# A change to a kernel

A Trainium2 kernel in raw Bass. Each change is traced through the code before it is run; then its result is given, and at the end why.

## The inputs

From the reference program:

~~~python
D_MODEL = 1024
BATCH = 1
SEQ = 1024
DEPTH = 1
MIX_WIDTH = D_MODEL
SB_HEADS = 8
SB_HEAD_DIM = 64
SB_WIDTH = SB_HEADS * SB_HEAD_DIM
SB_SCALE = SB_HEAD_DIM ** -0.5
MLA_HEADS = 4
QK_NOPE = 128
QK_ROPE = 64
V_DIM = 128
Q_LORA = 256
KV_LORA = 128
MLA_WIDTH = MLA_HEADS * V_DIM
MLA_SCALE = (QK_NOPE + QK_ROPE) ** -0.5
ROPE_BASE = 10000.0
IN_COLS = 3 * SB_WIDTH + Q_LORA + KV_LORA + QK_ROPE
D_FF = 4 * D_MODEL
BLOCK_Q = 128
NORM_EPS = 1e-6
_first_inputs = first_inputs
_narrow_inputs = first_inputs
DEPTH_2 = 2
BLOCK = 128
HEAD_DIM = 64
N_HEADS_FOX = 16
N_HEADS_DIL = 16
WIDTH_FOX = N_HEADS_FOX * HEAD_DIM
WIDTH_DIL = N_HEADS_DIL * HEAD_DIM
DIL_PATTERNS = ((128, 1), (512, 4), (2048, 16))
N_HEADS_RET = 4
RET_QK_DIM = 256
RET_V_DIM = 512
RET_CHUNK = 128
ROT_BASE = 10000.0
EPS = 1e-6
NEG = -1e30
N_EVEN = (DEPTH_2 + 1) // 2
N_ODD = DEPTH_2 // 2
EVEN_IN = 4 * WIDTH_FOX + N_HEADS_FOX + 4 * WIDTH_DIL
EVEN_MIX = WIDTH_FOX + WIDTH_DIL
f32 = jnp.float32
def setup_inputs(seed=0):
    out = dict(first_inputs(seed))
    for name, value in second_inputs(seed + 1).items():
        if name != "x":
            out[name + "_2"] = value
    return out
def setup_inputs(seed=0):
    import zlib
    import numpy as np
    out = dict(_drawn_inputs(seed))
    spreads = {}
    factors = {'even_norm_2': 8.0, 'even_b_f_2': 3.947, 'odd_norm_2': 64.0, 'final_norm_2': 7.38}
    for name, (base, spread) in spreads.items():
        noise = np.random.default_rng([zlib.crc32(name.encode()), seed]).standard_normal(out[name].shape)
        drawn = base * np.exp(spread * noise) if base else spread * noise
        out[name] = __import__('jax').numpy.asarray(drawn.astype(out[name].dtype))
    for name, factor in factors.items():
        out[name] = (out[name] * factor).astype(out[name].dtype)
    return out
~~~

## The kernel

This version passes the check below. Parts that the changes do not touch are left out, as marked.

~~~python
from contextlib import ExitStack
import numpy as np
import concourse.bass as bass
from concourse import mybir
ALU = mybir.AluOpType
ACT = mybir.ActivationFunctionType
F32 = mybir.dt.float32
FR = mybir.dt.float32r
BF16 = mybir.dt.bfloat16
I32 = mybir.dt.int32
P = 128
SEQ = 1024
D = 1024
KT = D // P
TT = SEQ // P
# ... lines 16 to 20 left out
MLA_HEADS, NOPE, ROPE, V_DIM = 4, 128, 64, 128
# ... lines 22 to 29 left out
RET_HEADS, RET_QK, RET_V = 4, 256, 512
# ... lines 31 to 42 left out
        self.sem = sem
        self.base = 0
    def at(self, v):
        return v + self.base
    def close(self, counts):
        self.base += counts
# ... lines 49 to 56 left out
    half = RET_QK // 2
# ... lines 58 to 73 left out
def program(nc, x, positions, attn_norm_g, w_in, q_a_norm_g, w_q_b, kv_a_norm_g, w_kv_b, sb_out_norm_g,
# ... lines 75 to 84 left out
    ps = top.enter_context(nc.psum_tensor("ps", [P, 8, HALF], F32))
# ... lines 86 to 150 left out
    part_done = sem("part_done")
# ... lines 152 to 169 left out
    block_done = sem("block_done")
    combined = sem("combined")
    copied = sem("copied")
    half_hi = sem("half_hi")
    half_ready = sem("half_ready")
    half_free = sem("half_free")
    half_sum = sem("half_sum")
    quarter_step = sem("quarter_step")
    quarter_sum = sem("quarter_sum")
    quarter_hi = sem("quarter_hi")
    quarter_ready = sem("quarter_ready")
    H = nc.dram_tensor("scratch_h", [SEQ, D], F32).ap()
    OM = nc.dram_tensor("scratch_o", [SEQ, D], F32).ap()
# ... lines 183 to 186 left out
    UH = sb0("u_hi", [P, KT, SEQ], FR)
    UL = sb0("u_lo", [P, KT, SEQ], FR)
# ... lines 189 to 193 left out
    R = sb0("roots_spread", [P, SEQ])
# ... lines 195 to 262 left out
    def turn_norm_stage(stage, segments, hi, lo, src=None, resident=None, save=None, ahead=None, opening=True,
# ... lines 264 to 269 left out
        GROUPS = (range(0, TT // 2), range(TT // 2, TT))
        GT_ = TT // 2
# ... lines 272 to 285 left out
        def bank(n):
# ... lines 287 to 491 left out
        for half in range(2):
# ... lines 493 to 580 left out
    def w_split(pool, w, it, per, u, loads=1, fresh=False, narrow=0):
# ... lines 582 to 595 left out
    def w_close(w, rounds, per, opening=True):
# ... lines 597 to 601 left out
    def w_load_all(sp, w, rounds, per, unit, ahead, loaded=0):
# ... lines 603 to 613 left out
    def w_split_all(pool, w, rounds, per, ahead, narrow=0):
# ... lines 615 to 628 left out
    def product(dst, lhs, rhs, first, last, opens=False, frees=False, onto=False):
        (lh, ll), (rh, rl) = lhs, rhs
        ins = nc.tensor.matmul(dst, lh, rh, start=first, stop=False, skip_group_check=onto)
        if opens:
            ins.then_inc(w_used.sem, 1)
        if frees:
            ins.then_inc(half_free.sem, 1)
        nc.tensor.matmul(dst, lh, rl, start=False, stop=False, skip_group_check=onto)
        return nc.tensor.matmul(dst, ll, rh, start=False, stop=last, skip_group_check=onto)
# ... lines 638 to 640 left out
    def dense_unit(w, u, dst, half, opens=False):
# ... lines 642 to 686 left out
    SUMS_AT = slice(3 * P, 3 * P + LATENTS * TT)
    def stick_stage(stage, rounds, weight, bases, w, low_units, latent_units, X, KR, CH, CL, PIECES_OF):
# ... lines 689 to 714 left out
        O = ps[:, 6, :]
# ... lines 716 to 780 left out
        with block:
# ... lines 782 to 846 left out
            def _(pe):
# ... lines 848 to 866 left out
                def scores(long, c):
# ... lines 868 to 873 left out
                    before = c - 2 if long else c - 1
# ... lines 875 to 948 left out
            def _(act):
# ... lines 950 to 1001 left out
                def store(p):
                    act.wait_ge(head_out.sem, head_out.at(4 * p + 4))
                    to = OM.rearrange("(t p) d -> p t d", p=P)[:, :, p * P:(p + 1) * P]
# ... lines 1005 to 1054 left out
            def _(dve):
# ... lines 1056 to 1065 left out
                def later(long, c):
# ... lines 1067 to 1072 left out
                    before = c - 2 if long else c - 1
# ... lines 1074 to 1180 left out
    def even_stage(stage, kinds, rounds, weight, bases, b_f, w, after, X):
# ... lines 1182 to 1191 left out
        GROUPS = 4
        HALF_TILES = TT // 2
# ... lines 1194 to 1214 left out
        S = [ps[:, 0:2, :].rearrange("p b c -> p (b c)"), ps[:, 2:4, :].rearrange("p b c -> p (b c)")]
        T = [ps[:, 4, :], ps[:, 5, :]]
        O = ps[:, 6, :]
        HALF_BANK = (7, 1, 3, 7, 7, 1, 3, 7)
        ND = 8
        steps = [(g, j) for g in range(GROUPS) for j in range((g % 2 + 1) * HALF_TILES)]
# ... lines 1221 to 1260 left out
        with block:
# ... lines 1262 to 1298 left out
            def _(pool):
# ... lines 1300 to 1303 left out
                def split(pair, u):
                    s = u % w.slots
                    pool.wait_ge(w_raw[s].sem, w_raw[s].at((pair * 2 + u // 2 + 1) * 16))
                    pool.wait_ge(dense_done.sem, dense_done.at(ND * pair + 2 * u - 2))
                    pool.sem_inc(w_go.sem, 1)
                    nc.gpsimd.tensor_copy(w.hi[:, s, :], w.raw[:, s, :]).then_inc(w_hi.sem, 1)
                    pool.wait_ge(w_hi.sem, w_hi.at(pair * per + u + 1))
                    nc.gpsimd.tensor_tensor(w.lo[:, s, :], w.raw[:, s, :], w.hi[:, s, :].bitcast(F32),
                                            ALU.subtract).then_inc(w_lo.sem, 1)
# ... lines 1313 to 1319 left out
                def split_ahead(u):
# ... lines 1321 to 1324 left out
                    nc.gpsimd.tensor_tensor(w.lo[:, u, :], w.raw[:, u, :], w.hi[:, u, :].bitcast(F32),
                                            ALU.subtract).then_inc(w_lo.sem, 1)
# ... lines 1327 to 1351 left out
                nc.gpsimd.tensor_tensor(f_lo, f_raw.rearrange("p (b c) -> p b c", c=HALF), f_hi.bitcast(F32),
                                        ALU.subtract).then_inc(forget_w.sem, 1)
# ... lines 1354 to 1361 left out
            def _(pe):
# ... lines 1363 to 1442 left out
                def attend(kind, nxt, it, left):
                    for n in range(NP):
# ... lines 1445 to 1457 left out
                        for e in eighths_at(n) if nxt else ():
                            half = e // 4
                            if e % 4 == 0:
                                if HALF_BANK[half] == 7:
                                    before = {0: 0, 3: 1, 4: 4, 7: 5}[half]
                                    pe.wait_ge(dense_out.sem, dense_out.at(ND * (it + 1) + before))
# ... lines 1464 to 1513 left out
            def _(act):
# ... lines 1515 to 1518 left out
                def split_of(pair, hh, i):
                    src, dst = ((QN, QHL), (KN, KHH), (KN, KHH))[i]
                    out_rows = main(1 - hh) if i == 2 else main(hh)
                    nc.scalar.activation(dst[out_rows, hh, :], src[main(hh), :], ACT.Copy).then_inc(split_hi.sem, 1)
                def v_hi(pair, g, bank):
# ... lines 1524 to 1529 left out
                    nc.scalar.activation(VS1[:, at, SB_DIM:P], rows[:, :, SB_DIM:P], ACT.Copy).then_inc(v_out_act.sem, 1)
# ... lines 1531 to 1553 left out
                def normal(pair, g, i):
# ... lines 1555 to 1557 left out
                    nc.scalar.activation(z, z, ACT.Copy, scale=inv[:, s:s + 1]).then_inc(normed.sem, 1)
# ... lines 1559 to 1565 left out
                def part_out(pair, g):
# ... lines 1567 to 1569 left out
                    nc.scalar.activation(part[main(hh), :], O[main(1 - hh), :], ACT.Copy).then_inc(part_done.sem, 1)
# ... lines 1571 to 1648 left out
            def _(dve):
# ... lines 1650 to 1663 left out
                def gate(pair, i):
                    if i == 0:
                        dve.wait_ge(gate_exp.sem, gate_exp.at(4 * pair + 3))
                        nc.vector.scalar_tensor_tensor(out=GE[:], in0=GN[:], scalar=0.0, in1=GE[:], op0=ALU.min,
                                                       op1=ALU.subtract).then_inc(gate_step.sem, 1)
# ... lines 1669 to 1682 left out
                def v_lo(pair, g, bank):
# ... lines 1684 to 1688 left out
                    nc.vector.tensor_tensor(VS1[:, at, 0:SB_DIM], rows[:, :, SB_DIM:P],
                                            VS1[:, at, SB_DIM:P].bitcast(F32), ALU.subtract).then_inc(v_out_dve.sem, 1)
# ... lines 1691 to 1720 left out
                def whole_out(pair, g):
# ... lines 1722 to 1725 left out
                    dve.wait_ge(part_done.sem, part_done.at(GROUPS * pair + g + 1))
# ... lines 1727 to 1869 left out
    def heads_stage(stage, C, CH, CL, rope_w, nope_w, kv_raw, kv_w, KR, RC, RS, QR, TR, QN, KN, QRP, KRH, KRL, V):
# ... lines 1871 to 1890 left out
        for it in range(2):
# ... lines 1892 to 1900 left out
        SPREAD, SUMS = 5, ps[:, 4, SUMS_AT]
        def wait_taken(engine, n):
# ... lines 1903 to 1907 left out
            else:
                engine.wait_ge(part_done.sem, part_done.at(ON_DVE.index(n) + 1))
# ... lines 1910 to 1912 left out
        with block:
            @block.gpsimd
            def _(pool):
# ... lines 1916 to 1919 left out
                nc.gpsimd.tensor_tensor(kv_w[1], kv_raw, kv_w[0].bitcast(F32), ALU.subtract).then_inc(w_lo.sem, 1)
# ... lines 1921 to 1954 left out
            def _(act):
# ... lines 1956 to 1960 left out
                nc.scalar.activation(KRH, KR[:], ACT.Copy).then_inc(split_hi.sem, 1)
# ... lines 1962 to 1990 left out
            def _(dve):
                dve.wait_ge(stats_done.sem, stats_done.at(LATENTS))
                nc.vector.tensor_scalar(q[:, 0:TT], SUMS[:, 0:TT], 1.0 / Q_LORA, EPS, ALU.mult, ALU.add)                    .then_inc(step_dve.sem, 1)
# ... lines 1994 to 2039 left out
                nc.vector.tensor_tensor(KRL, KR[:], KRH.bitcast(F32), ALU.subtract).then_inc(split_lo.sem, 1)
                for n in ON_DVE:
# ... lines 2042 to 2045 left out
                    nc.vector.tensor_tensor(KN[:, j, at], ps[:, n % BANKS, :], R[:, at], ALU.mult)\
                        .then_inc(part_done.sem, 1)
# ... lines 2048 to 2062 left out
    def latent_stage(stage, QN, KN, QRP, KRH, KRL, V, rows, x, g_sb, bias):
# ... lines 2064 to 2078 left out
        O = [ps[:, 5, :], ps[:, 6, :]]
# ... lines 2080 to 2115 left out
        with block:
# ... lines 2117 to 2124 left out
            def _(pe):
                def scores(long, c):
                    before = c - 1
                    if before >= 0:
                        pe.wait_ge(scores_taken.sem, scores_taken.at(index(long, before) + 1))
# ... lines 2130 to 2149 left out
                def weigh(h):
# ... lines 2151 to 2155 left out
                    to = O[c % 2][:, 0:V_DIM] if long else O[c % 2][:, V_DIM:2 * V_DIM]
# ... lines 2157 to 2183 left out
            def _(act):
# ... lines 2185 to 2204 left out
                def hi_of(t):
                    act.wait_ge(turned.sem, turned.at(t + 1))
                    nc.scalar.activation(UH[:, 0:W // P, t * P:t * P + P], TURN.rearrange("p (k c) -> p k c", c=P),
                                         ACT.Copy).then_inc(hi_done.sem, 1)
# ... lines 2209 to 2228 left out
            def _(dve):
# ... lines 2230 to 2268 left out
                def lo_of(t):
                    dve.wait_ge(hi_done.sem, hi_done.at(t + 1))
                    at = (slice(None), slice(0, W // P), slice(t * P, t * P + P))
                    nc.vector.tensor_tensor(UL[at], TURN.rearrange("p (k c) -> p k c", c=P), UH[at].bitcast(F32),
                                            ALU.subtract).then_inc(lo_done.sem, 1)
# ... lines 2274 to 2330 left out
    def rows_hi(act, buffers, k):
        act.wait_ge(y_raw[k % 2].sem, y_raw[k % 2].at(16 * (k // 2 + 1)))
        nc.scalar.activation(UH[:, k, :], buffers[k % 2], ACT.Copy).then_inc(rows_hi_done.sem, 1)
# ... lines 2334 to 2350 left out
        at = slice(k % 2 * HALF, k % 2 * HALF + HALF)
        rows = slice(t * P, t * P + P)
        product(ps[:, t, :], (UH[:, k, rows], UL[:, k, rows]), (w.hi[:, k // 2, at], w.lo[:, k // 2, at]), k == 0, False)
    def split_following(pool, w, u, own, used, narrow=False):
# ... lines 2355 to 2357 left out
        if used:
            pool.wait_ge(w_used.sem, w_used.at(used))
# ... lines 2360 to 2365 left out
        nc.gpsimd.tensor_tensor(lo, raw, hi.bitcast(F32), ALU.subtract).then_inc(w_lo.sem, 1)
    def out_stage(stage, ktiles, weight, residual, X, from_dram, w, ahead, before_loads=None, squared=False, save=None,
# ... lines 2368 to 2386 left out
        with block:
# ... lines 2388 to 2418 left out
            def _(pe):
                def late(t, k, opens):
                    s, kk = k // 2 % w.slots, k % 2
                    rhs = (w.hi[:, s, kk * HALF:(kk + 1) * HALF], w.lo[:, s, kk * HALF:(kk + 1) * HALF])
                    yh, yl = y(k)
# ... lines 2424 to 2441 left out
                for it in range(2):
                    for u in range(per - 2 if it and final is not None else per):
                        w_arrived(pe, w, it, per, u)
                        for kk in range(2):
# ... lines 2446 to 2451 left out
                            for t in ts:
                                if k == 0:
                                    pe.wait_ge(added.sem, added.at(TT * it + t + 1))
                                yh, yl = y(k)
# ... lines 2456 to 2465 left out
            def _(act):
# ... lines 2467 to 2472 left out
                if from_dram:
                    y_load(READY)
                    for k in range(READY, ktiles):
# ... lines 2476 to 2478 left out
                        nc.scalar.activation(y(k)[0], yraw[:, k % 2, :], ACT.Copy).then_inc(hi_done.sem, 1)
# ... lines 2480 to 2583 left out
    def mlp_stage(stage, up, down, h, w, save, first_gain, following):
        ctx = ExitStack()
        sb = allocator(ctx, stage)
        GT_ = 4
        PAIRS_ = GT_ // 2
        rounds = D_FF // (GT_ * P)
        per = 2 * GT_
# ... lines 2591 to 2596 left out
        EH = sb("sums_hi", [P, 3, KT // 2, HALF], FR)
        EL = sb("sums_lo", [P, 3, KT // 2, HALF], FR)
        XH = sb("hid_hi", [P, GT_, SEQ], FR)
        XL = sb("hid_lo", [P, GT_, SEQ], FR)
# ... lines 2601 to 2603 left out
        w_sum = sb("w_sum", [P, HALF])
        C = (R[:, 0:HALF], R[:, HALF:SEQ], third[:])
        unit = mlp_unit(up, down)
        H0, H1, HK = slice(0, HALF), slice(HALF, SEQ), KT // 2
        B11 = [(UH[:, k, H0], UL[:, k, H0]) for k in range(HK)]
# ... lines 2609 to 2626 stand in the diff
        def half_at(it, i):
            return i if it == 0 else FIRST_HALVES + (it - 1) * EACH + i
        def down_at(it, half, k):
            return half_at(it, (per if it == 0 else 7 * PAIRS_) + GT_ * half + k)
        def place(j):
            it = 0 if j < FIRST_HALVES else 1 + (j - FIRST_HALVES) // EACH
            return (j + min(it, 5)) % 7
        def slot(j):
            n = place(j)
            if n >= 4:
                return more_hi[:, n - 4, :], more_lo[:, n - 4, :]
            at = slice(n % 2 * HALF, n % 2 * HALF + HALF)
# ... lines 2639 to 2658 stand in the diff
            return 8 * it + 4 * (k // 2) + HID.index((k % 2, half)) + 1
        block = nc.Block()
        with block:
            @block.sync
            def _(sp):
# ... lines 2664 to 2672 left out
                sp.wait_ge(block_done.sem, block_done.at(done_before(rounds)))
# ... lines 2674 to 2683 left out
            def _(pool):
                sums_made = [0]
                def arrived(v):
                    pool.wait_ge(w_raw[v % 2].sem, w_raw[v % 2].at(16 * (v // 2 + 1)))
                def split(j, src):
# ... lines 2689 to 2695 stand in the diff
                    nc.gpsimd.tensor_tensor(lo, src, hi.bitcast(F32), ALU.subtract).then_inc(half_ready.sem, 1)
                def split_sum(j, a, b, op):
                    pool.wait_ge(half_ready.sem, half_ready.at(j - 2))
                    pool.sem_inc(w_go.sem, 1)
                    nc.gpsimd.tensor_tensor(w_sum[:], a, b, op).then_inc(half_sum.sem, 1)
                    sums_made[0] += 1
                    pool.wait_ge(half_sum.sem, half_sum.at(sums_made[0]))
                    split(j, w_sum[:])
                pool.wait_ge(lo_done.sem, lo_done.at(2 * KT))
                for it in range(rounds):
                    for p in range(PAIRS_):
                        v = it * per + 2 * p
                        if it == 0:
                            for u in (2 * p, 2 * p + 1):
# ... lines 2710 to 2712 left out
                                split(2 * u, w.raw[:, u % 2, H0])
                                split(2 * u + 1, w.raw[:, u % 2, H1])
                            continue
                        arrived(v)
# ... lines 2717 to 2729 stand in the diff
                            arrived(v)
                            split(down_at(it, half, k), w.raw[:, v % 2, (H0, H1)[k % 2]])
                w_open_pool(pool, w)
# ... lines 2733 to 2739 stand in the diff
                    nc.gpsimd.tensor_tensor(w.lo[:, u, :], w.raw[:, u, :], w.hi[:, u, :].bitcast(F32),
                                            ALU.subtract).then_inc(w_lo.sem, 1)
            @block.tensor
            def _(pe):
                def half_arrived(j):
                    if j < 2:
                        pe.wait_ge(w_lo.sem, w_lo.at(w.slots + 1))
                    else:
                        pe.wait_ge(half_ready.sem, half_ready.at(j - 1))
                def tile(j, k):
                    hi, lo = slot(j)
                    return hi[:, k * P:k * P + P], lo[:, k * P:k * P + P]
                def first_round():
                    for u in range(GT_):
                        half_arrived(2 * u + 1)
                        for half in range(2):
                            n = 2 * u + half
                            at = (H0, H1)[half]
                            if n >= 4:
                                pe.wait_ge(combined.sem, combined.at(n - 3))
                            for k in range(KT):
                                if u == 0:
                                    turn_arrived(pe, half, k)
                                frees = u > 0 and half == 0 and k == 0 or half == 1 and k == HK
                                last = product(ps[:, n % 4, :], tile(2 * u + k // HK, k % HK), (UH[:, k, at], UL[:, k, at]),
                                               k == 0, k == KT - 1, frees=frees)
                                if u == 0 and half == 0:
# ... lines 2767 to 2806 stand in the diff
                                if half == 0:
                                    pe.wait_ge(part_done.sem, part_done.at(hid_at(it, k, t0 // 4)))
                                hi, lo = slot(j)
                                for t in range(t0, t0 + 4):
                                    if i == 0:
                                        pe.wait_ge(added.sem, added.at(16 * it + half * TT + t + 1))
                                    if it + half + t0 + i == 0 and t == 2:
                                        pe.wait_ge(quarter_ready.sem, quarter_ready.at(EARLY_SUMS))
                                    frees = t == t0 and (t0 == 4 and k > 0 or t0 == 0 and i == 0)
                                    last = product(ps[:, 4 + t % 4, :],
                                                   (XH[:, k, t * P:t * P + P], XL[:, k, t * P:t * P + P]),
                                                   (hi, lo), i == 0, i == GT_ - 1, frees=frees)
                                    if i == GT_ - 1:
# ... lines 2820 to 2824 left out
                for it in range(1, rounds):
                    for p in range(PAIRS_):
                        blocks(it, p)
                    down_round(it)
                nc.tensor.transpose(ps[:, 0, 0:P], ident[:], ident[:]).then_inc(half_free.sem, 1)
                turn_ident(ps[:, 0, 0:P], 33)
            @block.scalar
            def _(act):
                steps = [0]
                def in_place(c, func):
# ... lines 2835 to 2870 stand in the diff
                for m in range(2 * TT):
                    half, t = divmod(m, TT)
                    act.wait_ge(added.sem, added.at(4 + 16 * (rounds - 1) + m + 1))
                    if m >= RING:
                        act.wait_ge(squares_dve.sem, squares_dve.at(m - RING + 1))
                    nc.scalar.activation(junk[:, m % RING, :], h[:, t, half * HALF:(half + 1) * HALF], ACT.Square,
                                         accum_out=sums[:, half, t:t + 1]).then_inc(squares.sem, 1)
            @block.vector
# ... lines 2879 to 2897 stand in the diff
                        .then_inc(quarter_ready.sem, 1)
                def quarters(which):
                    for i in which:
                        quarter(i)
                        if i not in (0, EARLY_SUMS):
                            quarter_low(i - 1)
                        if i == EARLY_SUMS - 1:
                            quarter_low(i)
                def low(it, n, c, u, half):
                    dve.wait_ge(square_done.sem, square_done.at(8 * it + n + 1))
                    nc.vector.tensor_tensor(XL[:, u, (H0, H1)[half]], C[c], XH[:, u, (H0, H1)[half]].bitcast(F32),
                                            ALU.subtract).then_inc(part_done.sem, 1)
                def relu(n):
                    dve.wait_ge(block_done.sem, block_done.at(n + 1))
                    if n >= 3:
                        dve.wait_ge(part_done.sem, part_done.at(n - 2))
                    nc.vector.tensor_scalar(C[n % 3], ps[:, n % 4, :], 0.0, None, ALU.max).then_inc(combined.sem, 1)
                def add(it, half, t):
                    dve.wait_ge(pv_done.sem, pv_done.at(16 * it + half * TT + t + 1))
                    v = h[:, t, half * HALF:(half + 1) * HALF]
# ... lines 2918 to 2949 stand in the diff
                    nc.vector.tensor_tensor_reduce(out=junk[:, m % RING, :], in0=junk[:, m % RING, :],
                                                   in1=first_gains[:, half * HALF:(half + 1) * HALF], scale=1.0,
                                                   scalar=0.0, op0=ALU.mult, op1=ALU.add,
# ... lines 2953 to 2955 left out
                nc.vector.tensor_tensor(gain_cols[:, GAIN_EVEN], gain_cols[:, GAIN_EVEN], gain_cols[:, GAIN_FINAL],
                                        ALU.mult)
                dve.wait_ge(turn_newton.sem, turn_newton.at(6))
# ... lines 2959 to 2971 stand in the diff
                    if it == rounds - 1:
                        dve.wait_ge(gain_out.sem, gain_out.at(1))
# ... lines 2974 to 2987 left out
        block_done.close(done_before(rounds))
        combined.close(combined_before(rounds))
        copied.close(copies_before(rounds))
# ... lines 2991 to 3000 stand in the diff
        pv_done.close(16 * rounds)
        squares.close(2 * TT)
        squares_dve.close(2 * TT)
        ctx.close()
    def retention_stage(stage, weight, w, after, X):
# ... lines 3006 to 3029 left out
        with block:
            @block.sync
            def _(sp):
# ... lines 3033 to 3036 left out
                for u in range(w.slots):
                    for dst, src in after(0, u)(w.raw[:, u, :]):
# ... lines 3039 to 3041 left out
                lead_load(sp, w, RET_HEADS * per, after)
            @block.gpsimd
            def _(pool):
                pool.wait_ge(turn_scaled.sem, turn_scaled.at(TT))
                w_split(pool, w, 0, per, 1, fresh=True, narrow=4)
# ... lines 3047 to 3050 left out
                for u in range(w.slots):
# ... lines 3052 to 3055 left out
                    nc.gpsimd.tensor_tensor(w.lo[:, u, :], w.raw[:, u, :], w.hi[:, u, :].bitcast(F32),
                                            ALU.subtract).then_inc(w_lo.sem, 1)
# ... lines 3058 to 3060 left out
            def _(pe):
                def narrow(it, u):
                    w_arrived(pe, w, it, per, u)
                    s, a = u % w.slots, u % 2
                    for parity in range(2):
                        for half in range(2):
                            dst = ps[:, 4 * (u // 2) + 2 * parity + half, :]
                            at = slice(half * HALF, half * HALF + HALF)
                            for kk in range(4):
                                k = 4 * a + kk
                                wc = slice(kk * RET_QK + parity * P, kk * RET_QK + parity * P + P)
                                last = product(dst, (w.hi[:, s, wc], w.lo[:, s, wc]), (UH[:, k, at], UL[:, k, at]),
# ... lines 3073 to 3101 left out
                for it in range(RET_HEADS):
# ... lines 3103 to 3130 left out
                    def turn_keys(c):
                        pe.wait_ge(gate_taken.sem, gate_taken.at(8 * it + c + 1))
                        for t in range(2):
                            at = slice((2 * c + t) * P, (2 * c + t) * P + P)
                            for i in range(2):
                                to = t * RET_QK + i * P
# ... lines 3137 to 3270 left out
            def _(dve):
# ... lines 3272 to 3278 left out
                with dve.Fori(0, RET_HEADS) as it:
# ... lines 3280 to 3299 left out
                    def gate_log(j):
                        c = NV * it + j
                        dve.wait_ge(gate_exp.sem, gate_exp.at(4 * c + 3))
                        nc.vector.scalar_tensor_tensor(out=GE[:], in0=GT[:, j, :], scalar=0.0, in1=GE[:], op0=ALU.min,
                                                       op1=ALU.subtract).then_inc(gate_step.sem, 1)
# ... lines 3305 to 3477 left out
~~~

## The check

Each version is built for the chip and then run in the instruction-level simulator with its race detector on. The run must end, and the outputs must be finite and agree with the reference within bounds. A version can fail by a data race, a semaphore race, a deadlock, NaN or inf, wrong values, a read of memory that it has not written, or a refusal by the build. The simulator fills memory that was never written with NaN and refuses most reads of bytes that still belong to an earlier tile. The race detector takes semaphore waits and drains, with what follows from them, as order. Queue order serves between TensorE's matmuls and transposes, except in the row-tile case below; on another engine it does not order a compute instruction's write after an earlier compute instruction's read, whatever the distance. It also counts as data races, when nothing orders them, two engines on one PSUM bank and 32-partition quadrant, reads included; two matmuls from different row tiles of one tiling mode into one bank and quadrant; and two Pool instructions in which different Q7 cores both read or both write the same 16 partitions, the cores being counted from each operand's start partition. A wait on an engine's compute instruction covers its earlier compute instructions. Most reads of SBUF or PSUM bytes last written under another tensor's name are refused, padding included.

## Change 1, to the kernel above

~~~diff
--- before.py
+++ after.py
@@ -2609,18 +2609,16 @@
         B12 = [(UH[:, k, H1], UL[:, k, H1]) for k in range(HK)]
         B21 = [(UH[:, HK + k, H0], UL[:, HK + k, H0]) for k in range(HK)]
         B22 = [(UH[:, HK + k, H1], UL[:, HK + k, H1]) for k in range(HK)]
-        S11_22, S11_12, S21_22 = ([(EH[:, i, k, :], EL[:, i, k, :]) for k in range(HK)] for i in range(3))
-        SUMS = [(B11[k], B22[k], ALU.add, S11_22[k]) for k in range(HK)] \
-            + [(B11[k], B12[k], ALU.add, S11_12[k]) for k in range(HK)] \
-            + [(B21[k], B22[k], ALU.add, S21_22[k]) for k in range(HK)] \
-            + [(B12[k], B22[k], ALU.subtract, B12[k]) for k in range(HK)] \
-            + [(B21[k], B11[k], ALU.subtract, B21[k]) for k in range(HK)]
-        EARLY_SUMS = 3 * HK
-        EARLY_AT = [range(3 * n // 2, 3 * (n + 1) // 2) for n in range(8)]
+        T1, T2, T4 = ([(EH[:, i, k, :], EL[:, i, k, :]) for k in range(HK)] for i in range(3))
+        T3 = B12
+        OUT_OF = [t[k] for k in range(HK) for t in (T1, T2)] + T4 + T3
+        EARLY_SUMS = 2 * HK
         def sum_bank(i):
             return ps[:, (6 if i < EARLY_SUMS else 2) + i % 2, :]
-        M1, M5, M3, M2, M4, M6, M7 = range(7)
-        ROWS_OF = {M1: S11_22, M5: B22, M3: B12, M2: B11, M4: B21, M6: S11_12, M7: S21_22}
+        P1, P5, P6, P2, P7, P4, P3 = range(7)
+        ROWS_OF = {P1: B11, P5: T1, P6: T2, P2: B21, P7: T3, P4: T4, P3: B22}
+        MADE_AS = {P1: 0, P5: 1, P6: 2, P3: 3, P2: 4, P7: 5, P4: 6}
+        USED_AS = {made: m for m, made in MADE_AS.items()}
         FIRST_HALVES = 2 * per
         EACH = 7 * PAIRS_ + 2 * GT_
         HALVES = FIRST_HALVES + (rounds - 1) * EACH
@@ -2639,20 +2637,25 @@
             return w.hi[:, n // 2, at], w.lo[:, n // 2, at]
         def held_before(j):
             return max((i for i in range(j) if place(i) == place(j)), default=None)
+        def used(j):
+            if j < FIRST_HALVES:
+                return j
+            it, i = divmod(j - FIRST_HALVES, EACH)
+            if i >= 7 * PAIRS_:
+                return j
+            return half_at(it + 1, i // 7 * 7 + USED_AS[i % 7])
         def unit_ends(v):
             it, u = divmod(v, per)
             if it == 0:
                 return half_at(0, 2 * u + 1)
-            return half_at(it, 7 * (u // 2) + 6) if u < GT_ else half_at(it, 7 * PAIRS_ + 2 * (u - GT_) + 1)
+            return half_at(it, 7 * (u // 2) + 5 + u % 2) if u < GT_ else half_at(it, 7 * PAIRS_ + 2 * (u - GT_) + 1)
         def done_before(it):
             return 8 * min(it, 1) + 7 * PAIRS_ * max(it - 1, 0)
         def combined_before(it):
-            return 8 * min(it, 1) + 6 * PAIRS_ * max(it - 1, 0)
+            return 8 * min(it, 1) + 5 * PAIRS_ * max(it - 1, 0)
         def copies_before(it):
-            return 3 * PAIRS_ * max(it - 1, 0)
-        def banks(p):
-            return (0, 1, 2, 3) if p % 2 == 0 else (0, 3, 2, 1)
-        HID = ((0, 1), (1, 0), (1, 1), (0, 0))
+            return 2 * PAIRS_ * max(it - 1, 0)
+        HID = ((0, 0), (1, 1), (1, 0), (0, 1))
         def hid_at(it, k, half):
             if it == 0:
                 return 2 * k + half + 1
@@ -2689,7 +2692,7 @@
                     hi, lo = slot(j)
                     before = held_before(j)
                     if before is not None:
-                        pool.wait_ge(half_free.sem, half_free.at(before + 1))
+                        pool.wait_ge(half_free.sem, half_free.at(used(before) + 1))
                     pool.sem_inc(w_go.sem, 1)
                     nc.gpsimd.tensor_copy(hi, src).then_inc(half_hi.sem, 1)
                     pool.wait_ge(half_hi.sem, half_hi.at(j - 1))
@@ -2717,13 +2720,13 @@
                         arrived(v + 1)
                         A11, A12, A21, A22 = (w.raw[:, s, at] for s in range(2) for at in (H0, H1))
                         j = half_at(it, 7 * p)
-                        split_sum(j + M1, A11, A22, ALU.add)
-                        split_sum(j + M5, A11, A12, ALU.add)
-                        split(j + M3, A11)
-                        split_sum(j + M2, A21, A22, ALU.add)
-                        split(j + M4, A22)
-                        split_sum(j + M6, A21, A11, ALU.subtract)
-                        split_sum(j + M7, A12, A22, ALU.subtract)
+                        split(j + MADE_AS[P1], A11)
+                        split_sum(j + MADE_AS[P5], A21, A22, ALU.add)
+                        split_sum(j + MADE_AS[P6], w_sum[:], A11, ALU.subtract)
+                        split_sum(j + MADE_AS[P3], A12, w_sum[:], ALU.subtract)
+                        split(j + MADE_AS[P2], A12)
+                        split_sum(j + MADE_AS[P7], A11, A21, ALU.subtract)
+                        split(j + MADE_AS[P4], A22)
                     for half in range(2):
                         for k in range(GT_):
                             v = it * per + GT_ + 2 * half + k // 2
@@ -2733,7 +2736,7 @@
                 for u in range(w.slots):
                     pool.wait_ge(w_raw[u].sem, w_raw[u].at(rounds * per // 2 * 16 + 16))
                     last = max(j for j in range(HALVES) if place(j) // 2 == u)
-                    pool.wait_ge(half_free.sem, half_free.at(last + 1))
+                    pool.wait_ge(half_free.sem, half_free.at(used(last) + 1))
                     pool.sem_inc(w_go.sem, 1)
                     nc.gpsimd.tensor_copy(w.hi[:, u, :], w.raw[:, u, :]).then_inc(w_hi.sem, 1)
                     pool.wait_ge(w_hi.sem, w_hi.at(1 + u + 1))
@@ -2767,40 +2770,39 @@
                                     turn_rows(pe, h, KT + k)
                             last.then_inc(block_done.sem, 1)
                 def blocks(it, p):
-                    a, b, e, c = banks(p)
                     j = half_at(it, 7 * p)
-                    made = combined_before(it) + 6 * p
+                    copies = copies_before(it) + 2 * p
+                    made = combined_before(it) + 5 * p
                     fresh = it == 1 and p == 0
                     def block_product(m, bank, onto=False):
-                        half_arrived(j + m)
+                        half_arrived(j + MADE_AS[m])
                         for k in range(HK):
-                            last = product(ps[:, bank, :], tile(j + m, k), ROWS_OF[m][k], k == 0 and not onto,
+                            last = product(ps[:, bank, :], tile(j + MADE_AS[m], k), ROWS_OF[m][k], k == 0 and not onto,
                                            k == HK - 1, frees=k == 0, onto=onto)
                         last.then_inc(block_done.sem, 1)
-                    def free_of(n):
-                        pe.wait_ge(combined.sem, combined.at(made if fresh else made - 6 + n))
-                    free_of(3)
                     if fresh:
-                        pe.wait_ge(quarter_ready.sem, quarter_ready.at(HK))
-                    block_product(M1, a)
-                    free_of(4)
-                    block_product(M5, b)
-                    free_of(5)
+                        pe.wait_ge(combined.sem, combined.at(8))
+                    else:
+                        pe.wait_ge(copied.sem, copied.at(copies))
+                        pe.wait_ge(combined.sem, combined.at(made - 1))
+                    block_product(P1, 0)
                     if fresh:
-                        pe.wait_ge(quarter_ready.sem, quarter_ready.at(5 * HK))
-                    block_product(M3, e)
-                    free_of(6)
-                    block_product(M2, c)
-                    pe.wait_ge(combined.sem, combined.at(made + 2))
-                    block_product(M4, b)
-                    block_product(M6, e, True)
-                    pe.wait_ge(combined.sem, combined.at(made + 4))
-                    block_product(M7, b, True)
+                        pe.wait_ge(quarter_ready.sem, quarter_ready.at(len(OUT_OF)))
+                    else:
+                        pe.wait_ge(combined.sem, combined.at(made))
+                    block_product(P5, 2)
+                    block_product(P6, 1)
+                    pe.wait_ge(copied.sem, copied.at(copies + 1))
+                    block_product(P2, 0, True)
+                    block_product(P7, 3)
+                    pe.wait_ge(combined.sem, combined.at(made + 1))
+                    block_product(P4, 1)
+                    pe.wait_ge(combined.sem, combined.at(made + 3))
+                    block_product(P3, 2, True)
                 def down_round(it):
                     for half in range(2):
                         for t0 in range(0, TT, 4):
-                            order = (0, 1, 3, 2) if it and half == 0 and t0 == 0 else range(GT_)
-                            for i, k in enumerate(order):
+                            for i, k in enumerate(range(GT_)):
                                 j = down_at(it, half, k)
                                 if t0 == 0:
                                     half_arrived(j)
@@ -2835,36 +2837,36 @@
                     nc.scalar.activation(c, c, func).then_inc(step_act.sem, 1)
                     steps[0] += 1
                     act.wait_ge(step_act.sem, step_act.at(steps[0]))
-                def copy_block(it, p, m, bank, to, lows):
+                def from_bank(it, p, m, to, func, lows):
                     act.wait_ge(block_done.sem, block_done.at(done_before(it) + 7 * p + m + 1))
                     act.wait_ge(part_done.sem, part_done.at(lows))
-                    nc.scalar.activation(to, bank, ACT.Copy).then_inc(copied.sem, 1)
+                    nc.scalar.activation(to, ps[:, 0, :], func).then_inc(copied.sem, 1)
                 def quarter_high(i):
                     act.wait_ge(quarter_sum.sem, quarter_sum.at(i + 1))
-                    nc.scalar.activation(SUMS[i][3][0], sum_bank(i), ACT.Copy).then_inc(quarter_hi.sem, 1)
+                    nc.scalar.activation(OUT_OF[i][0], sum_bank(i), ACT.Copy).then_inc(quarter_hi.sem, 1)
                 turn_act(act, GAIN_MLP, spread=False)
                 for n in range(8):
                     u, half = divmod(n, 2)
                     act.wait_ge(combined.sem, combined.at(n + 1))
                     in_place(C[n % 3], ACT.Square)
                     nc.scalar.activation(XH[:, u, (H0, H1)[half]], C[n % 3], ACT.Copy).then_inc(square_done.sem, 1)
-                    for i in EARLY_AT[n]:
-                        quarter_high(i)
-                for i in range(EARLY_SUMS, len(SUMS)):
+                    quarter_high(n)
+                for i in range(EARLY_SUMS, len(OUT_OF)):
                     quarter_high(i)
                 for it in range(1, rounds):
                     for p in range(PAIRS_):
-                        a, b, e, c = banks(p)
-                        copy_block(it, p, M1, ps[:, a, :], C[2], 8 * it + 4 * p - (1 if it > 1 or p else 0))
-                        copy_block(it, p, M5, ps[:, b, :], C[1], 8 * it + 4 * p - (2 if it > 1 or p else 0))
-                        for at, c_, (f, half) in zip((2, 4, 5, 6), (1, 1, 2, 0), HID):
-                            if at == 4:
-                                act.wait_ge(combined.sem, combined.at(combined_before(it) + 6 * p + 3))
-                                copy_block(it, p, M2, ps[:, c, :], C[1], 8 * it + 4 * p + 1)
-                            act.wait_ge(combined.sem, combined.at(combined_before(it) + 6 * p + at))
-                            in_place(C[c_], ACT.Relu)
-                            in_place(C[c_], ACT.Square)
-                            nc.scalar.activation(XH[:, 2 * p + f, (H0, H1)[half]], C[c_], ACT.Copy)\
+                        lows = 8 * it + 4 * p
+                        made = combined_before(it) + 5 * p
+                        from_bank(it, p, P1, C[2], ACT.Copy, lows - (1 if it > 1 or p else 0))
+                        for n, (c, (f, half)) in enumerate(zip((0, 0, 2, 1), HID)):
+                            if n == 0:
+                                from_bank(it, p, P2, C[0], ACT.Relu, lows)
+                                act.wait_ge(copied.sem, copied.at(copies_before(it) + 2 * p + 2))
+                            else:
+                                act.wait_ge(combined.sem, combined.at(made + 2 + n))
+                                in_place(C[c], ACT.Relu)
+                            in_place(C[c], ACT.Square)
+                            nc.scalar.activation(XH[:, 2 * p + f, (H0, H1)[half]], C[c], ACT.Copy)\
                                 .then_inc(square_done.sem, 1)
                 act.wait_ge(gain_in.sem, gain_in.at(16))
                 nc.scalar.activation(first_gains[:], first_gains[:], ACT.Square).then_inc(gain_out.sem, 1)
@@ -2879,19 +2881,39 @@
             def _(dve):
                 steps = [0]
                 def quarter(i):
-                    (xh, xl), (yh, yl), op, out = SUMS[i]
                     t = sum_bank(i)
                     if i >= 2:
                         dve.wait_ge(quarter_ready.sem, quarter_ready.at(i - 1))
                     if i == EARLY_SUMS:
-                        dve.wait_ge(block_done.sem, block_done.at(8))
-                    nc.vector.tensor_tensor(t, xh.bitcast(F32), xl.bitcast(F32), ALU.add).then_inc(quarter_step.sem, 1)
-                    dve.wait_ge(quarter_step.sem, quarter_step.at(2 * i + 1))
-                    nc.vector.tensor_tensor(t, t, yh.bitcast(F32), op).then_inc(quarter_step.sem, 1)
-                    dve.wait_ge(quarter_step.sem, quarter_step.at(2 * i + 2))
-                    nc.vector.tensor_tensor(t, t, yl.bitcast(F32), op).then_inc(quarter_sum.sem, 1)
+                        dve.wait_ge(combined.sem, combined.at(8))
+                    if i < EARLY_SUMS and i % 2 == 0:
+                        (xh, xl), (yh, yl) = B12[i // 2], B11[i // 2]
+                    elif i < EARLY_SUMS:
+                        xh, xl = B22[i // 2]
+                    elif i < EARLY_SUMS + HK:
+                        (xh, xl), (yh, yl) = B21[i - EARLY_SUMS], T2[i - EARLY_SUMS]
+                    else:
+                        (xh, xl), (yh, yl) = B22[i - EARLY_SUMS - HK], B12[i - EARLY_SUMS - HK]
+                        if i == EARLY_SUMS + HK:
+                            dve.wait_ge(block_done.sem, block_done.at(8))
+                    if i < EARLY_SUMS and i % 2 == 1:
+                        dve.wait_ge(quarter_sum.sem, quarter_sum.at(i))
+                        nc.vector.tensor_tensor(t, xh.bitcast(F32), sum_bank(i - 1), ALU.subtract)\
+                            .then_inc(quarter_step.sem, 1)
+                        steps[0] += 1
+                        dve.wait_ge(quarter_step.sem, quarter_step.at(steps[0]))
+                        nc.vector.tensor_tensor(t, t, xl.bitcast(F32), ALU.add).then_inc(quarter_sum.sem, 1)
+                        return
+                    nc.vector.tensor_tensor(t, xh.bitcast(F32), yh.bitcast(F32), ALU.subtract)\
+                        .then_inc(quarter_step.sem, 1)
+                    steps[0] += 1
+                    dve.wait_ge(quarter_step.sem, quarter_step.at(steps[0]))
+                    nc.vector.tensor_tensor(t, t, xl.bitcast(F32), ALU.add).then_inc(quarter_step.sem, 1)
+                    steps[0] += 1
+                    dve.wait_ge(quarter_step.sem, quarter_step.at(steps[0]))
+                    nc.vector.tensor_tensor(t, t, yl.bitcast(F32), ALU.subtract).then_inc(quarter_sum.sem, 1)
                 def quarter_low(i):
-                    out = SUMS[i][3]
+                    out = OUT_OF[i]
                     dve.wait_ge(quarter_sum.sem, quarter_sum.at(i + 1))
                     dve.wait_ge(quarter_hi.sem, quarter_hi.at(i + 1))
                     nc.vector.tensor_tensor(out[1], sum_bank(i), out[0].bitcast(F32), ALU.subtract)\
@@ -2918,32 +2940,30 @@
                     nc.vector.scalar_tensor_tensor(out=v, in0=ps[:, 4 + t % 4, :], scalar=ROOT_SQUARE[:, t:t + 1], in1=v,
                                                    op0=ALU.mult, op1=ALU.add).then_inc(added.sem, 1)
                 def blocks_out(it, p):
-                    a, b, e, c = banks(p)
                     done = done_before(it) + 7 * p
-                    made = combined_before(it) + 6 * p
+                    made = combined_before(it) + 5 * p
+                    copies = copies_before(it) + 2 * p
                     def after(m):
                         dve.wait_ge(block_done.sem, block_done.at(done + m + 1))
-                    copies = copies_before(it) + 3 * p
-                    dve.wait_ge(copied.sem, copied.at(copies + 2))
+                    dve.wait_ge(copied.sem, copied.at(copies + 1))
+                    after(P6)
                     dve.wait_ge(part_done.sem, part_done.at(8 * it + 4 * p))
-                    nc.vector.tensor_tensor(C[0], C[2], ps[:, b, :], ALU.subtract).then_inc(combined.sem, 1)
-                    after(M3)
-                    nc.vector.tensor_tensor(C[1], ps[:, e, :], C[1], ALU.add).then_inc(combined.sem, 1)
-                    after(M2)
+                    nc.vector.tensor_tensor(C[1], ps[:, 1, :], C[2], ALU.add).then_inc(combined.sem, 1)
+                    low(it, 4 * p, 0, 2 * p, 0)
+                    after(P7)
                     dve.wait_ge(combined.sem, combined.at(made + 1))
-                    nc.vector.tensor_tensor(C[2], C[2], ps[:, c, :], ALU.subtract).then_inc(combined.sem, 1)
-                    low(it, 4 * p, 1, 2 * p, 1)
-                    after(M4)
-                    dve.wait_ge(copied.sem, copied.at(copies + 3))
-                    nc.vector.tensor_tensor(C[1], ps[:, b, :], C[1], ALU.add).then_inc(combined.sem, 1)
-                    after(M6)
+                    nc.vector.tensor_tensor(C[2], ps[:, 3, :], C[1], ALU.add).then_inc(combined.sem, 1)
+                    dve.wait_ge(combined.sem, combined.at(made + 2))
+                    dve.wait_ge(part_done.sem, part_done.at(8 * it + 4 * p + 1))
+                    nc.vector.tensor_tensor(C[0], ps[:, 2, :], C[2], ALU.add).then_inc(combined.sem, 1)
+                    after(P4)
                     dve.wait_ge(combined.sem, combined.at(made + 3))
-                    nc.vector.tensor_tensor(C[2], ps[:, e, :], C[2], ALU.add).then_inc(combined.sem, 1)
-                    low(it, 4 * p + 1, 1, 2 * p + 1, 0)
-                    after(M7)
-                    nc.vector.tensor_tensor(C[0], ps[:, b, :], C[0], ALU.add).then_inc(combined.sem, 1)
-                    low(it, 4 * p + 2, 2, 2 * p + 1, 1)
-                    low(it, 4 * p + 3, 0, 2 * p, 0)
+                    nc.vector.tensor_tensor(C[2], ps[:, 1, :], C[2], ALU.add).then_inc(combined.sem, 1)
+                    low(it, 4 * p + 1, 0, 2 * p + 1, 1)
+                    after(P3)
+                    nc.vector.tensor_tensor(C[1], ps[:, 2, :], C[1], ALU.add).then_inc(combined.sem, 1)
+                    low(it, 4 * p + 2, 2, 2 * p + 1, 0)
+                    low(it, 4 * p + 3, 1, 2 * p, 1)
                 def scaled_square(m):
                     half, t = divmod(m, TT)
                     dve.wait_ge(squares.sem, squares.at(m + 1))
@@ -2959,13 +2979,13 @@
                 dve.wait_ge(lo_done.sem, lo_done.at(2 * KT))
                 for n in range(8):
                     relu(n)
-                    quarters(EARLY_AT[n])
+                    quarters(range(n, n + 1))
                     low(0, n, n % 3, n // 2, n % 2)
-                for m in range(2 * TT):
-                    add(0, m // TT, m % TT)
-                    if m % 2 == 0:
-                        quarters(range(EARLY_SUMS + m // 2, EARLY_SUMS + m // 2 + 1))
-                quarter_low(len(SUMS) - 1)
+                for g in range(4):
+                    quarters(range(EARLY_SUMS + 2 * g, EARLY_SUMS + 2 * g + 2))
+                    for m in range(4 * g, 4 * g + 4):
+                        add(0, m // TT, m % TT)
+                quarter_low(len(OUT_OF) - 1)
                 for it in range(1, rounds):
                     for p in range(PAIRS_):
                         blocks_out(it, p)
@@ -2991,10 +3011,10 @@
         half_hi.close(HALVES - 2)
         half_ready.close(HALVES - 2)
         half_free.close(HALVES)
-        half_sum.close(5 * PAIRS_ * (rounds - 1))
-        quarter_step.close(2 * len(SUMS))
+        half_sum.close(4 * PAIRS_ * (rounds - 1))
+        quarter_step.close(HK + 2 * 3 * HK)
         for m in (quarter_sum, quarter_hi, quarter_ready):
-            m.close(len(SUMS))
+            m.close(len(OUT_OF))
         for m in (square_done, part_done):
             m.close(8 * rounds)
         step_act.close(8 + 16 * (rounds - 1))
~~~

### Trace

1. Hunks in order.
- 2609: Strassen sums replaced by Winograd `T1,T2,T4` in EH/EL and `T3 = B12` in place; `OUT_OF` has 16 entries, `EARLY_SUMS` = 8; `MADE_AS`/`USED_AS` orders.
- 2637: `used(j)`, `unit_ends`, 5 combined and 2 copied per pair, new `HID`.
- 2692, 2736: `half_free` waits go through `used`.
- 2720: Pool split order, chained through `w_sum`.
- 2770: PE blocks on banks 0,2,1,0,3,1,2; down order plain.
- 2837: ACT `from_bank` reads bank 0; new C order.
- 2881: DVE `quarter` formulas in `sum_bank`.
- 2940: DVE `blocks_out`.
- 2979: quarter schedule.
- 3011: closes.

2. Algebra. Pool makes A11, S1=A21+A22, S2=S1−A11, S4=A12−S2, A12, S3=A11−A21, A22 at places 0..6 for P1,P5,P6,P3,P2,P7,P4. Quarters: T1=B12−B11, T2=B22−T1, stored T4=B21−T2, T3=B22−B12. The stored T4 is the negative of Winograd's T2−B21, so U3+P4 gives C21. C11=P1+P2 accumulates on bank 0. C[1]=P6+P1=U2, C[2]=P7+U2=U3, C[0]=P5+U3=C22, C[2]=U3+P4=C21, C[1]=(P5+P3)+U2=C12. `HID` is (0,0),(1,1),(1,0),(0,1), matching both ACT's order and the `low` calls. The old P1-type pairing A11·B11 shows the same block convention. The values agree.

3. Counts. `quarter_step`: four odd early quarters give 1, twelve give 2, total 28 = `HK + 2*3*HK`. `half_sum` is 4 per pair. `step_act`: 1+2+2+2 = 7 per pair, 14 per round, against the unchanged `step_act.close(8 + 16*(rounds-1))` = 120. Actual increments: 8+14·7 = 106. The old code had 8 per pair, 16 per round, 120. So the base advances 14 past the real count. This needs resolving.

4. `close` does `self.base += counts`, and `at(v)` returns `v + base`. After `mlp_stage` the base is 14 above the semaphore value. Any later `wait_ge(step_act.sem, step_act.at(n))` asks for n+14 increments of that stage. The usage pattern is increment then wait on the same engine at once, `act.wait_ge(step_act.sem, step_act.at(steps[0]))`; the first such wait would need 15 with 1 issued, and ACT would block itself for ever. Is `step_act` used later? The close line shown as context is `step_act.close(8 + 16 * (rounds - 1))`, the last line of the last hunk, and the diff shows no correction. `step_act` is absent from the printed list of MLP-only semaphores (`block_done` … `quarter_ready`), so it is declared among the shared ones, and `step_dve` is seen in `heads_stage`. Parts of the later stages, such as `even_stage` and `retention_stage`, are left out; a later use is not printed. Other ACT `step_act` increments within the MLP stage are not printed either, and they would have broken the old total of 120.

5. Quarter banks. Early i uses banks 6,7. Odd i reads `sum_bank(i-1)` after `quarter_sum.at(i)`, while ACT's `quarter_high(i-1)` reads that bank. Order on DVE: n=0 `relu(0)`, `quarter(0)`, no low since i=0, `low(0)`. `low(0)` waits `square_done` 1, which precedes `quarter_high(0)` on ACT. n=1: `relu(1)` waits `block_done` 2; `quarter(1)` waits only `quarter_sum` 1, its own engine's count; i<2 skips `quarter_ready`. It then reads bank 6 through `nc.vector.tensor_tensor(t, xh, sum_bank(i-1), subtract)`. ACT's `quarter_high(0)` reads bank 6 after `quarter_sum` 1. Does anything order the two? DVE's wait on `quarter_hi.at(1)` is in `quarter_low(0)`, which comes after `quarter(1)`. `block_done` 2 is PE's n=1 product, with no `combined` wait below n=4. ACT's copy does not wait on `quarter_step`. The two reads of bank 6, all quadrants, by two engines are unordered. The Trainium skill, page "PSUM — Partial Sum Buffer", states that a ScalarE read with a VectorE read on one bank and quadrant collides, and the check counts it as a data race.

6. The same for i=3, 5, 7. `quarter(3)` waits `quarter_ready.at(2)`, from `quarter_low(1)`, which covers `quarter_hi` 2 only. `quarter_high(2)` reads bank 6 and raises `quarter_hi` to 3. `low(0,2)` waits `square_done` 3, issued on ACT before `quarter_high(2)`. `relu(3)` waits `part_done` 1 and `block_done` 4; PE n=3 has no combined wait. `half_arrived(3)` follows Pool, whose `half_free` waits come from PE. No path runs from `quarter_high(2)` to `quarter(3)`. In the old code each quarter touched only its own bank, so this access is new. The race recurs at every odd early quarter.

7. Is the operand form legal? That instruction has one PSUM input (`sum_bank(i-1)`), one SBUF input and a PSUM fp32 output. The others have `t` plus one SBUF input, or two SBUF inputs from partition 0. `from_bank` with Relu reads PSUM and writes SBUF. `product` with `onto=True` passes `skip_group_check`. The build has no printed ground to refuse.

8. Late quarters. i=8 uses bank 2 (i=9 bank 3) after `combined.at(8)`, so `relu(6)`, `relu(7)` have read them. It reads T2[0] = OUT_OF[1], low half covered by `quarter_ready.at(7)`. i=11 reads T2[3] = OUT_OF[7] after `quarter_ready` 10. i=12.. overwrite B12 through `quarter_high`, after `block_done` 8 and after early reads. PE's P5 on bank 2 waits `quarter_ready` 16, reached by the final `quarter_low(15)`; the adds before it need only `down_round(0)`. No cycle appears.

9. Blocks, it=1 p=0: made=8, copies=0. P2 onto bank 0 waits `copied` 1, ACT's copy of P1. P4 on bank 1 waits `combined` 9, the U2 read. P3 onto bank 2 waits `combined` 11, the C22 read. For p=1: made=13, P1 waits `copied` 2 and `combined` 12 (covers banks 1 and 3), P5 waits 13 (bank 2's last read). ACT's Relu of P2 into C[0] waits `part_done` 8; for p=1, 12, all four lows. Its copy into C[2] waits lows−1 = 11, the low of C[2]. These close. DVE's C[2] write at U3 follows `combined` made+1.

10. Pool slots. PE frees in use order, so `used` maps made index to use index: P3 made at 3, used at 6. Slot reuse is at least 6 splits back, and 6 only at a round change. For the next pair's place 3 the wait is on the previous P3, which needs only earlier splits. With lag 6, split j waits on use of j−6, whose `used` value is at most (j−6)+3; P2 at made 4 is used third and needs splits up to 4 of its own pair. The waits point backward. `unit_ends`: raw slot 0 is last read at made 5 (S3), slot 1 at 6, matching `5 + u % 2`.

11. Weighing. The bank-6 read pair of steps 5 and 6 rests on printed lines, is unordered on every schedule, and arises in round 0 of `mlp_stage`. The `step_act` miscount of steps 3 and 4 can only hang a later stage and depends on lines left out. The forecast is a data race, the ACT/DVE PSUM bank conflict at `quarter(1)` against `quarter_high(0)`, with deadlock as the second possibility.

Verdict before the run: it fails with a data race (chance of passing: 3 in 100).

### Result

The version failed with a data race.

~~~text
PsumBankConflict: PSUM bank conflict (core 0): DVE READ(ps) and the earlier Activation READ(ps) both use PSUM bank 6, partitions 0-31, and nothing orders them: the earlier instruction is Activation instruction #620 and engine DVE is only synchronized with Activation instructions through #619.
Prior Instruction I-11738 : ACT Activation wait:S[quarter_sum]>=1 out=[dt.float32r@mlp_sums_hi_set:[[6144, 128], [1, 512]]] in=[dt.float32@ps_set+3072:[[4096, 128], [1, 512]], 0, 1, 0] func=ActivationFunctionType.Copy  update:S[quarter_hi]++1
Current Instruction I-12299 : DVE TensorTensor wait:S[quarter_sum]>=1 out=[dt.float32@ps_set+3584:[[4096, 128], [1, 512]]] in=[dt.float32@all_u_hi_set+4608:[[8192, 128], [1, 512]], dt.float32@ps_set+3072:[[4096, 128], [1, 512]]] op=AluOpType.subtract  update:S[quarter_step]++1
~~~

## Trying a fix

Step 5 found it: I-11738, waiting `quarter_sum` 1, is `quarter_high(0)`; I-12299 is `quarter(1)`, both reading bank 6. A repair must make every odd `quarter` wait for `quarter_hi`. Step 3's count of 106 against `step_act.close`'s 120 is mended too.

~~~diff
--- before.py
+++ after.py
@@ -2898,5 +2898,5 @@
                             dve.wait_ge(block_done.sem, block_done.at(8))
                     if i < EARLY_SUMS and i % 2 == 1:
-                        dve.wait_ge(quarter_sum.sem, quarter_sum.at(i))
+                        dve.wait_ge(quarter_hi.sem, quarter_hi.at(i))
                         nc.vector.tensor_tensor(t, xh.bitcast(F32), sum_bank(i - 1), ALU.subtract)\
                             .then_inc(quarter_step.sem, 1)
@@ -3018,5 +3018,5 @@
         for m in (square_done, part_done):
             m.close(8 * rounds)
-        step_act.close(8 + 16 * (rounds - 1))
+        step_act.close(8 + 14 * (rounds - 1))
         pv_done.close(16 * rounds)
         squares.close(2 * TT)
~~~

Count `i` of `quarter_hi` comes from `quarter_high(i - 1)`, which itself waited for `quarter_sum` `i`, so both the finished sum and the ACT read are ordered before the DVE read. ACT needs only `relu(i - 1)` and that sum first, so no cycle forms. The close now matches 8 + 14·7 = 106. Remaining risks are left-out uses of `steps` on DVE, left-out bank users, and the reference bounds. Chance of passing: 85 in 100.

The patched version passed the check.

The run confirms the `quarter_hi` wait, which cures the collision; the patched version was not run on a chip. "Every odd `quarter`" is too wide: among odd quarters only 1, 3, 5 and 7 read the previous bank. Their subtraction no longer overlaps ACT's copy. Waiting in `quarter(i)` on `quarter_ready.at(i)`, after moving `quarter_low(i - 1)` ahead, would also serve. The `step_act` hunk matches the printed count, but the pass does not prove that it was needed.

## Why change 1 failed

The rule comes from the check and from the Trainium skill, page "PSUM — Partial Sum Buffer": two engines on one bank and quadrant collide, reads included. Before the change DVE read a finished sum, which ACT reads too, only in `quarter_low`, behind `quarter_hi.at(i + 1)`. On a chip (not run), the page gives a collision error and wrong read data when the two reads overlap.

The trace in hindsight. Step 5 decided it, naming the engines, the bank and the missing `quarter_hi` wait; step 6 extended it correctly.

Step 2's remark on an old pairing A11·B11 is false: no old product had A11 and B11 alone as its operands, since `M1` took sums on both sides and `M3` paired A11 with B12 − B22. The algebra of the new products is right without it.

Step 3 holds: its count of 106 against 120 is right. Step 4's warning that "ACT would block itself for ever" depends on a later stage waiting on `step_act`, in left-out lines, as it said. The patched version corrects that close line together with the wait, so its pass does not show whether the old line would have caused a hang. Step 10's "used third" is a slip: the order P1, P5, P6, P2 makes P2 the fourth product, at index 3, and the step's conclusion is unchanged.

To carry over. When a rewrite makes VectorE read a PSUM bank that ScalarE also evacuates, check that waits, direct or through other engines, put one access after the other's completion wherever the two share a 32-partition quadrant. A wait by both readers on the producer's count alone orders neither reader against the other.
